# A change to a kernel

A Trainium2 kernel in Tile. Each change is traced through the code before it is run; then its result is given, and at the end why.

## The inputs

From the reference program:

~~~python
D_MODEL = 1024
BATCH = 1
SEQ = 2048
DEPTH = 2
DEC_BATCH = 8
DEC_SEQ = 8
PAST_LEN = 4096
PAGE_SIZE = 128
N_A = DEPTH // 2
N_B = DEPTH - N_A
D_RNN = D_MODEL
N_RNN_BLOCKS = 8
RNN_BLOCK = D_RNN // N_RNN_BLOCKS
CONV_W = 4
RGLRU_C = 8.0
N_HEADS = 16
HEAD_DIM = D_MODEL // N_HEADS
D_ATTN = N_HEADS * HEAD_DIM
Q_BLOCK = 128
EPS = 1e-6
kernel_name = "hawk_fox_yoco_step"
_drawn_inputs = setup_inputs
def setup_inputs(seed: int = 0) -> dict:
    key = jax.random.key(seed)
    ks = list(jax.random.split(key, 32))
    f32 = jnp.float32
    n_pages = PAST_LEN // PAGE_SIZE
    n_used = DEC_BATCH * n_pages
    n_pool = n_used + n_used // 4
    nrm = lambda k, s, sc: jax.random.normal(k, s, f32) * sc
    x_prompt = nrm(ks[0], (BATCH, SEQ, D_MODEL), 1.0)
    x_sample = nrm(ks[1], (DEC_BATCH, DEC_SEQ, D_MODEL), 1.0)
    b_f = jax.random.uniform(ks[2], (N_HEADS,), f32, 1.0, 6.0)
    cache_k = nrm(ks[3], (n_pool, PAGE_SIZE, N_HEADS, HEAD_DIM), 1.0)
    cache_v = nrm(ks[4], (n_pool, PAGE_SIZE, N_HEADS, HEAD_DIM), 1.0)
    cache_logf = jax.nn.log_sigmoid(nrm(ks[5], (n_pool, PAGE_SIZE, N_HEADS), 1.0) + b_f)
    state_rnn = nrm(ks[6], (N_A, DEC_BATCH, D_RNN), 0.5)
    state_conv = nrm(ks[7], (N_A, DEC_BATCH, CONV_W - 1, D_RNN), 1.0)
    page_table = jax.random.permutation(ks[8], n_pool)[:n_used].reshape(DEC_BATCH, n_pages).astype(jnp.int32)
    p_lam = jax.random.uniform(ks[9], (N_A, D_RNN), f32, 0.9, 0.999)
    return {
        "x_prompt": x_prompt,
        "x_sample": x_sample,
        "cache_k": cache_k,
        "cache_v": cache_v,
        "cache_logf": cache_logf,
        "state_rnn": state_rnn,
        "state_conv": state_conv,
        "page_table": page_table,
        "a_pre_norm": 1.0 + nrm(ks[10], (N_A, D_MODEL), 0.05),
        "a_post_norm": 1.0 + nrm(ks[11], (N_A, D_MODEL), 0.05),
        "a_w_in": nrm(ks[12], (N_A, D_MODEL, 2 * D_RNN), D_MODEL ** -0.5),
        "a_conv_w": nrm(ks[13], (N_A, CONV_W, D_RNN), CONV_W ** -0.5),
        "a_conv_b": nrm(ks[14], (N_A, D_RNN), 0.02),
        "a_w_ga": nrm(ks[15], (N_A, N_RNN_BLOCKS, RNN_BLOCK, RNN_BLOCK), RNN_BLOCK ** -0.5),
        "a_b_ga": nrm(ks[16], (N_A, D_RNN), 0.1),
        "a_w_gx": nrm(ks[17], (N_A, N_RNN_BLOCKS, RNN_BLOCK, RNN_BLOCK), RNN_BLOCK ** -0.5),
        "a_b_gx": nrm(ks[18], (N_A, D_RNN), 0.1),
        "a_lambda": jnp.log(p_lam) - jnp.log1p(-p_lam),
        "a_w_out": nrm(ks[19], (N_A, D_RNN, D_MODEL), D_RNN ** -0.5),
        "kv_norm": 1.0 + nrm(ks[20], (D_MODEL,), 0.05),
        "w_kv": nrm(ks[21], (D_MODEL, 2 * D_ATTN + N_HEADS), D_MODEL ** -0.5),
        "b_f": b_f,
        "b_pre_norm": 1.0 + nrm(ks[22], (N_B, D_MODEL), 0.05),
        "b_post_norm": 1.0 + nrm(ks[23], (N_B, D_MODEL), 0.05),
        "b_w_in": nrm(ks[24], (N_B, D_MODEL, 2 * D_ATTN), D_MODEL ** -0.5),
        "b_w_out": nrm(ks[25], (N_B, D_ATTN, D_MODEL), D_ATTN ** -0.5),
    }
def setup_inputs(seed=0):
    import zlib
    import numpy as np
    out = dict(_drawn_inputs(seed))
    spreads = {}
    factors = {}
    for name, (base, spread) in spreads.items():
        noise = np.random.default_rng([zlib.crc32(name.encode()), seed]).standard_normal(out[name].shape)
        drawn = base * np.exp(spread * noise) if base else spread * noise
        out[name] = __import__('jax').numpy.asarray(drawn.astype(out[name].dtype))
    for name, factor in factors.items():
        out[name] = (out[name] * factor).astype(out[name].dtype)
    return out
~~~

## The kernel

This version passes the check below. Parts that the changes do not touch are left out, as marked.

~~~python
from contextlib import ExitStack
from functools import partial
from itertools import islice
import concourse.bass as bass
import concourse.tile as tile
from concourse import mybir
from concourse.bass import ds
from concourse.masks import make_identity
from concourse._compat import with_exitstack
F32 = mybir.dt.float32
F32R = mybir.dt.float32r
I32 = mybir.dt.int32
# ... lines 13 to 17 left out
P = 128
D = 1024
KB = 8
SEQ = 2048
# ... lines 22 to 29 left out
WC = 256 + H
# ... lines 31 to 53 left out
class Turns:
    def __init__(self, nc, pattern):
        table = {"V": nc.vector, "G": nc.gpsimd, "A": nc.scalar}
        self.engines = [table[c] for c in pattern]
        self.i = 0
# ... lines 59 to 63 left out
ORDER = mybir.DependencyInfo(mybir.DependencyClass.NoSync, mybir.DependencyReason.DATA)
def f(ap):
    return ap.bitcast(F32)
@with_exitstack
def tile_hawk_fox(
    ctx: ExitStack,
    tc: tile.TileContext,
    x_prompt, x_sample, cache_k, cache_v, cache_logf, state_rnn, state_conv, page_table,
    a_pre_norm, a_post_norm, a_w_in, a_conv_w, a_conv_b, a_w_ga, a_b_ga, a_w_gx, a_b_gx,
    a_lambda, a_w_out, kv_norm, w_kv, b_f, b_pre_norm, b_post_norm, b_w_in, b_w_out,
    y_p, y_s, k_p, v_p, logf_p, rnn_p, conv_p, k_s, v_s, logf_s, rnn_s, conv_s,
):
    nc = tc.nc
    V, A, G, T, S = nc.vector, nc.scalar, nc.gpsimd, nc.tensor, nc.sync
    def cp(eng, out, in_):
        if eng is A:
            A.copy(out, in_)
        elif eng is G:
            G.tensor_scalar(out, in_, 1.0, 0.0, op0=ALU.mult, op1=ALU.add)
        else:
            V.tensor_copy(out, in_)
    def tt(eng, out, a, b, op):
        eng.tensor_tensor(out, a, b, op=op)
    place = {}
# ... lines 88 to 93 stand in the diff
        first = mms[0]().ins
        for d in after:
# ... lines 96 to 104 stand in the diff
    yp_flat = y_p.rearrange("o t d -> (o t) d")
    ks_flat = k_s.rearrange("b q h d -> (b q) (h d)")
    kp_flat = k_p.rearrange("o t h d -> (o t) (h d)")
    vs_flat = v_s.rearrange("b q h d -> (b q) (h d)")
    vp_flat = v_p.rearrange("o t h d -> (o t) (h d)")
    lfs_flat = logf_s.rearrange("b q h -> (b q) h")
    lfp_flat = logf_p.rearrange("o t h -> (o t) h")
    class SC:
        def __init__(self, i, t0, n, width):
            self.i, self.t0 = i, t0
            self.samp = NSAMP if i == 0 else 0
            self.cols = self.samp + n
            self.g0 = 0 if i == 0 else NSAMP + t0
            ng = -(-self.cols // width)
            nt = n // P
            edges = [0] + [self.samp + P * (nt * j // ng if i == 0 else -(-nt * j // ng)) for j in range(1, ng + 1)]
            self.groups = [(lo, hi - lo) for lo, hi in zip(edges, edges[1:])]
            self.mh = max(w for _, w in self.groups)
            self.tiles = [(0, NSAMP, True, 0)] if i == 0 else []
            self.tiles += [(self.samp + j, P, False, t0 + j) for j in range(0, n, P)]
    def super_chunks(sizes, width):
        assert sum(sizes) == SEQ
        return [SC(i, sum(sizes[:i]), n, width) for i, n in enumerate(sizes)]
    sca, scb = super_chunks(CHUNKS_A, 384), super_chunks(CHUNKS_B, 512)
# ... lines 129 to 131 left out
    for s in sca:
        s.oh, s.ol = ({c0: dt_(f"o{x}{s.i}_{c0}", [D, C]) for c0, C in s.groups} for x in "hl")
# ... lines 134 to 174 left out
    psum = {}
    def mmp(name="mm"):
        return psum["mm"].tile([P, 512], F32, name=name, tag="mm", bufs=4)
    def tpp(name="tp"):
        return psum["mm"].tile([P, 512], F32, name=name, tag="tp", bufs=2)
    small = ctx.enter_context(tc.tile_pool(name="small", bufs=4))
    def rsqrt(ss, m, scale, post=None, w=1):
# ... lines 182 to 184 left out
        for it in range(3):
# ... lines 186 to 191 left out
            if it == 2 and post is not None:
# ... lines 193 to 212 left out
    psum["mm"] = banks(lin, "mm0", 6)
    def prologue():
        with tc.tile_pool(name="pro", bufs=1, side="right") as pro:
# ... lines 216 to 227 left out
            for k in range(KB):
                T.transpose(tp[:, k * 43:(k + 1) * 43], rows[:, k * P:(k + 1) * P], ident[:43, :43])
# ... lines 230 to 244 left out
    def cache_sums(pro):
# ... lines 246 to 251 left out
        for b4 in range(2):
# ... lines 253 to 264 left out
            T.matmul(pre_ps[:, :H], lst[:, :], tot[:, :], start=True, stop=True)
# ... lines 266 to 281 left out
    class Later:
        def __init__(self):
            self.t, self.q = 0, []
        def after(self, d, fn):
            self.q.append((self.t + d, fn))
        def tick(self):
            self.t += 1
            due = [fn for t, fn in self.q if t <= self.t]
            self.q = [e for e in self.q if e[0] > self.t]
            for fn in due:
                fn()
        def flush(self):
            while self.q:
# ... lines 295 to 299 left out
    def mm3(ps, lh, ll, rh, rl, nk):
        for k in range(nk):
            T.matmul(ps, lh(k), rh(k), start=(k == 0), stop=False)
            T.matmul(ps, lh(k), rl(k), start=False, stop=False)
            T.matmul(ps, ll(k), rh(k), start=False, stop=(k == nk - 1))
    stage, wkeep = ExitStack(), ExitStack()
    wpool = {"st": sbuf(stage, "stage", "right"), "ns": 3}
    wkept = sbuf(wkeep, "slots")
    wslots = [(wkept, 0), (wkept, 1), (wkept, 2), (wpool["st"], 3)]
    def wtile(k):
        pool, i = wslots.pop(0)
        wslots.append((pool, i))
# ... lines 312 to 314 left out
    class Weights:
        def __init__(self, parts, g=None):
            self.parts, self.g = parts, g
            self.st, self.t = [], []
        def fetch(self):
# ... lines 320 to 325 left out
            self.st.append(st)
        def split(self):
            kh = len(self.t)
            wh, wl, st = (t[:, :, :self.w] for t in (*wtile(4), self.st[kh]))
            if self.g is None:
# ... lines 331 to 337 left out
            self.t.append((wh, wl))
        def ready(self):
            while len(self.t) < 2:
# ... lines 341 to 344 left out
        def h(self, lo, hi):
            return lambda k: self.t[k // 4][0][:, k % 4, lo:hi]
        def l(self, lo, hi):
            return lambda k: self.t[k // 4][1][:, k % 4, lo:hi]
    class Feed:
        def __init__(self, todo):
            self.todo = [Weights(*a) for a in todo]
        def fetch(self):
            free = wpool["ns"] - sum(len(w.st) - len(w.t) for w in self.todo)
            for w in self.todo:
                while free > 0 and len(w.st) < 2:
                    w.fetch()
                    free -= 1
        def split(self):
            w = self.todo[0] if self.todo else None
            if w and len(w.t) < len(w.st):
                w.split()
        def take(self):
            return self.todo.pop(0).ready()
    class Out:
        def __init__(self, src, slots):
            self.src, self.slots = src, slots
            self.raw, self.t = [], []
        def place(self, pool):
            self.pool = pool
            return self
        def fetch(self):
            j, q = divmod(len(self.raw), 4)
            if j < 2:
                raw = wpool["st"].tile([P, 4 * WC], F32, name="wst", tag="wst", bufs=wpool["ns"])[:, :1024].rearrange("p (k m) -> p k m", k=2)
                S.dma_start(raw[:, :, :], self.src[q * 256:(q + 1) * 256, j * 512:(j + 1) * 512].rearrange("(k p) m -> p k m", p=P))
                self.raw.append(raw)
        def split(self, n):
            while len(self.t) < n:
                i = len(self.t)
                if i < self.slots:
# ... lines 381 to 383 left out
                raw = self.raw[i]
                cp(A, wh, raw[:, :, :])
                tt(V, wl, raw[:, :, :], f(wh), ALU.subtract)
                self.t.append((wh, wl))
# ... lines 388 to 393 left out
    def alloc_groups(pool, s, lo, hi):
        return [alloc_x(pool, s.groups[g][1], g) for g in range(lo, hi)]
# ... lines 396 to 403 left out
    def turn(xt, m, xh, xl, col):
        for q in range(2):
            ps = tpp("tps")
            for k in range(4):
                T.transpose(ps[:, k * P:k * P + m], xt[:m, (q * 4 + k) * P:(q * 4 + k + 1) * P], ident[:m, :m])
            view = ps[:, :].rearrange("p (k t) -> p k t", k=4)[:, :, :m]
            evac_pair(xh[:, q * 4:q * 4 + 4, col:col + m], xl[:, q * 4:q * 4 + 4, col:col + m], view)
    class Norm0:
        def __init__(self, s, pool):
            self.s, self.pool = s, pool
            self.apreB = pool.tile([P, D], F32, name="apreB")
            self.xts, self.n = [], 0
            self.load(0)
            S.dma_start(self.apreB[:, :], a_pre_norm.broadcast_to([P, D]))
            for i in range(1, A0_BUFS):
                self.load(i)
        def load(self, i):
            if i < len(self.s.tiles):
# ... lines 422 to 424 left out
                self.xts.append(xt)
        def norm(self, n):
            todo = list(range(self.n, min(self.n + n, len(self.s.tiles))))
            self.n += len(todo)
            if not todo:
                return todo
            parts = small.tile([P, 2, 4], F32, name="sq8", tag="sq8")
            if self.s.tiles[todo[0]][2]:
                G.memset(parts[:, :, 0:1], 1.0)
            for k, i in enumerate(todo):
# ... lines 435 to 440 left out
            w = len(todo)
            tt(V, ss[:, :w], parts[:, 0, :w], parts[:, 1, :w], ALU.add)
            r = rsqrt(ss[:, :w], P, 1.0 / D, w=w)
            for k, i in enumerate(todo):
                m, xt = self.s.tiles[i][1], self.xts[i]
                V.scalar_tensor_tensor(xt[:m, :], xt[:m, :], r[:m, k:k + 1], self.apreB[:m, :], op0=ALU.mult, op1=ALU.mult)
            return todo
        def turned(self, xs, todo):
            while todo:
                for i in todo:
                    col, m, samp, tok = self.s.tiles[i]
                    g = max(g for g, (lo, _) in enumerate(self.s.groups) if lo <= col)
# ... lines 453 to 455 left out
                todo = self.norm(2)
                yield done
    def phase_a1(s, xs, a0, covered, feed, wk, out, then, begin):
        mh = s.mh
        sm = s.samp
        def front(n, c0, C, ups, us, up, W):
# ... lines 462 to 476 left out
            if s is sca[-1] and c0 == s.groups[-1][0]:
# ... lines 478 to 504 left out
        def scan(n, c0, C, a, w, ti, tg):
# ... lines 506 to 516 left out
            if s is sca[-1] and c0 == s.groups[-1][0]:
# ... lines 518 to 529 left out
        def decayed(tr, ti):
            n, c0, C, uc, uh, ul, tg, gh, gl = pend
            a, w = decay(n, c0, C, uc, tr, ti)
            ready.append((n, c0, C, a, w, ti, tg))
            if n == KB - 1:
                A.activation(w, w, AF.Sqrt, scale=0.25)
                scans.append(ready.pop())
            elif len(ready) == len(s.groups):
                w = ws.pop(n)
# ... lines 539 to 541 left out
        for n in range(KB):
# ... lines 543 to 550 left out
            for gi, (c0, C) in enumerate(s.groups):
                while covered < c0 + C:
# ... lines 553 to 579 left out
                if scans:
                    scan(*scans.pop(0))
# ... lines 582 to 594 left out
        scan(*scans.pop(0))
# ... lines 596 to 598 left out
        while scans:
            scan(*scans.pop(0))
    def states(s, pool):
        for st, cnt, done in ((st_s, 32, s.i == 0), (st_p, 4, s is sca[-1])):
            if not done:
                continue
            for j in range(2):
# ... lines 606 to 608 left out
                for k in range(4):
                    T.transpose(ps[:cnt, k * P:(k + 1) * P], st[:, j * 4 + k, :], ident[:, :])
# ... lines 611 to 617 left out
    def phase_a2(s, out, pool, put):
        lds, yps = {}, {}
        def load(i):
# ... lines 621 to 625 left out
            c0 = max(lo for lo, _ in s.groups if lo <= col)
            for lo, hi in ((0, 4), (4, KB)) if i < 2 else ((0, KB),):
                for t, d in ((oh, s.oh[c0]), (ol, s.ol[c0])):
                    S.dma_start(f(t[:, lo:hi, :m]), d[lo * P:hi * P, col - c0:col - c0 + m].rearrange("(k p) t -> p k t", p=P))
# ... lines 630 to 671 left out
        later.after(5, lambda: states(s, pool))
        for n, (i, j) in enumerate(jobs):
# ... lines 674 to 677 left out
            if j == 1:
                post(i)
                load(i + 2)
                later.after(3, lambda i=i: finish(i))
            yield 24 * 216
    def logf(s, pool):
# ... lines 684 to 698 left out
        for g0 in range(0, len(pts), 4):
            grp = pts[g0:g0 + 4]
            ps = tpp("lt")
            for j, (i, (col, m, samp, tok)) in enumerate(grp):
                T.transpose(ps[:H, j * P:(j + 1) * P], lf[:, i, :], ident[:, :])
# ... lines 704 to 720 left out
    def phase_b(s, x, feed, nk, early, order):
        def part(t, k, c0, n):
            return t[:, k, c0:c0 + n] if t.shape[1] == KB else t[:, c0 // P:(c0 + n) // P, k, :]
        xh, xl = (partial(part, t) for t in x)
        sm, nt = s.samp, len(s.tiles)
        with ExitStack() as es:
# ... lines 727 to 731 left out
            def keys(grp, cc, fb):
                w = len(grp) * P
                ps = tpp("kt")
                for j, (kf, tok) in enumerate(grp):
                    T.transpose(ps[:, j * P:(j + 1) * P], kf[:, fb * P:(fb + 1) * P], ident[:, :])
# ... lines 737 to 743 left out
            def token_major(kind, cc):
# ... lines 745 to 749 left out
                for i, (col, m, samp, tok) in enumerate(s.tiles):
# ... lines 751 to 765 left out
                    elif isk:
                        kfs.append((kf, tok))
                        if len(kfs) == 4 or i == nt - 1:
                            for fb in range(2):
                                later.after(2 + fb, lambda grp=kfs, cc=cc, fb=fb: keys(grp, cc, fb))
# ... lines 771 to 782 left out
            def feature_major(kind, cc):
                W = feed.take()
                for fb in range(2):
                    r = cc * 2 + fb
                    for c0, nn in s.groups:
# ... lines 788 to 807 left out
                        else:
# ... lines 809 to 811 left out
                            (A if s is scb[-1] and cc == 3 else S).dma_start(sg_d[r * P:(r + 1) * P, pt:pt + w], tg[:, so:nn])
# ... lines 813 to 825 left out
            for _ in forget:
                pass
    def sample_c(pool, lf):
# ... lines 829 to 836 left out
        T.matmul(ps[:H, :NSAMP], lf[:NSAMP, 0, :], lb[:, :], start=True, stop=True)
# ... lines 838 to 840 left out
    def drain(gen):
        for _ in gen:
# ... lines 843 to 846 left out
    class Side:
        def __init__(self, gen):
            self.gen, self.spent, self.live = gen, 0.0, True
        def upto(self, cost):
            while self.live and self.spent < cost:
# ... lines 852 to 863 left out
    known = set()
    def decode(es, turns, nraw, nktr, ahead):
# ... lines 866 to 868 left out
        G.affine_select(maskN[:, :], maskN[:, :], pattern=[[-1, DS]], compare_op=ALU.is_ge, fill=NEG, base=0,
                        channel_multiplier=1)
        qmask = pool.tile([P, DS], F32, name="qmask")
        V.tensor_reduce(qmask[:, :], ident[:, :].rearrange("p (a q) -> p q a", q=DS), axis=AX.X, op=ALU.add)
        rawn = pool.tile([P, 512], F32, name="rawn")
        G.memset(rawn[:, :], 0.0)
        pcs = [pool.tile([P, 64], F32, name=f"dpc{i}") for i in range(2)]
        for pc in pcs:
            G.memset(pc[:, :], 0.0)
        mx = pool.tile([P, P], F32, name="dmx")
        G.memset(mx[:, :], 0.0)
        mr = pool.tile([P, 16, DS], F32, name="dmr")
        G.memset(mr[:, :, :], 0.0)
        pn = pool.tile([32, 8, 32], F32, name="pn")
        G.memset(pn[:, :, :], 0.0)
        amask = pool.tile([P, 4], F32, name="amask")
        G.memset(amask[:, :], 0.0)
        for q in range(4):
            G.memset(amask[q * 32:(q + 1) * 32, q:q + 1], 1.0)
        sel = pool.tile([P, 64], F32, name="sel")
        tt(V, sel[:, :], ident[:, 0:64], ident[:, 64:128], ALU.add)
        qw = pool.tile([P, 4, 4, 32], F32, name="qw")
        last, qbs = [], {}
        def bank(name, tag="d"):
# ... lines 893 to 898 stand in the diff
            with ExitStack() as order:
                if len(last) >= 3:
                    order.enter_context(tc.issue_after(last[-3]))
# ... lines 902 to 907 stand in the diff
                page = cache[ds(regs[i], 1), :, hg * 8:(hg + 1) * 8, :]
                d = S.dma_start(raw[:, i, :], page.rearrange("o k h d -> (o k) (h d)"))
                came.append(d)
            last.append(d.ins)
            if ahead:
                place["S"] = d.ins
            return raw, came
        def new_rows(rows, b, hg):
            assert known >= {("k" if rows is ks_d else "v", hg * 2 + c) for c in range(2)}
            S.dma_start(rawn[:DS, :], rows[b * DS:(b + 1) * DS, hg * 512:(hg + 1) * 512])
            return rawn
        def fetch_q(b):
            qb = qbs[b] = pool.tile([P, 4, KB, DS], F32, name="qb", tag="qb")
            for a in range(4):
                S.dma_start(qb[a * 32:(a + 1) * 32], qs_d[b])
        def place_q(b, hg, pr):
            G.tensor_tensor(
                qw[:, pr].rearrange("p x (m q) -> p x m q", m=4),
                qbs[b][:, :, hg * 4 + pr, :].unsqueeze(2).to_broadcast([P, 4, 4, DS]),
                amask[:, :].unsqueeze(1).unsqueeze(3).to_broadcast([P, 4, 4, DS]), op=ALU.mult)
        class Turn:
            def __init__(self, it):
                self.b, self.hg = turns[it]
                self.next = turns[it + 1] if it + 1 < len(turns) else None
                self.dl, self.raws = Later(), []
# ... lines 933 to 935 left out
        def keys(t, xs):
            dl = t.dl
# ... lines 938 to 943 left out
                S.dma_start(t.cn[:, :, :], cn_d[hg * 8:(hg + 1) * 8, b * DS:(b + 1) * DS].unsqueeze(0).to_broadcast([DS, 8, DS]))
            def scores(g, pp, kt):
                sp = bank("dS", "d" if ahead or pp == 0 else "o")
                def score(h, x, a):
                    blk = (h * 2 + x) * 32
                    return T.matmul(sp[a * 32:(a + 1) * 32, h * P:(h + 1) * P], qw[:, pp * 2 + h // 2, h % 2 * 2 + x, :],
                                    kt[:, :, a, blk:blk + 32], start=(x == 0), stop=(x == 1))
                together([partial(score, h, x, a) for h in range(4) for x in range(2) for a in range(4)], beside=True)
                sv = t.sc[:, g * 4:(g + 1) * 4, pp * 4:(pp + 1) * 4, :].rearrange("p n h i -> p h n i")
                tt(V, sv, sp[:, :].rearrange("p (h n i) -> p h n i", h=4, n=4), sv, ALU.subtract)
                V.tensor_reduce(gmx[:, g, pp * 4:(pp + 1) * 4], sv, axis=AX.XY, op=ALU.max)
            def new_scores(raw):
                kx = (spare() if ahead else pool.tile([P, 512], F32, name="kx", tag="kx"))[:, :512]
                V.transpose(kx, raw[:, :])
                sp = bank("dS")
                def score(h, x):
                    blk = (h * 2 + x) * 32
                    return T.matmul(sp[:32, h * DS:(h + 1) * DS], qw[:, h // 2, h % 2 * 2 + x, :], kx[:, blk:blk + DS],
                                    start=(x == 0), stop=(x == 1))
                together([partial(score, h, x) for h in range(8) for x in range(2)])
                tt(V, t.cn[:, :, :], sp[:DS, :64].rearrange("p (h j) -> p h j", h=8), t.cn[:, :, :], ALU.subtract)
                tt(V, t.cn[:, :, :], t.cn[:, :, :], maskN[:, :].unsqueeze(1).to_broadcast([DS, 8, DS]), ALU.add)
                V.tensor_reduce(gmx[:DS, 2, :], t.cn[:, :, :], axis=AX.X, op=ALU.max)
# ... lines 967 to 981 stand in the diff
                    yield QK
        def softmax(t):
            dl = t.dl
            b, hg, gmx = t.b, t.hg, t.gmx
            if not ahead:
                t.raws = [pages(cache_v, b, hg, x) for x in range(2)]
# ... lines 988 to 993 stand in the diff
            m1 = pool.tile([8, DS], F32, name="dm1", tag="dm1")
            V.tensor_reduce(m1[:, :], mp[:8, :P].rearrange("h (a q) -> h q a", q=DS), axis=AX.X, op=ALU.max)
            V.tensor_scalar(mr[:8, :, :], m1[:, :].unsqueeze(1).to_broadcast([8, 16, DS]), -1.0, 0.0, op0=ALU.mult, op1=ALU.add)
            T.matmul(mp[:, P:P + 8], mr[:, :, :].rearrange("h a q -> h (a q)"), ident[:, :8], start=True, stop=True)
            nm = pool.tile([P, 8], F32, name="dnm", tag="dnm")
            V.tensor_copy(nm[:, :], mp[:, P:P + 8])
            if t.next and t.next[1] == 0:
                fetch_q(t.next[0])
            yield 3 * HOP
            ss = pool.tile([P, 2, 8], F32, name="dss", tag="dss")
            tt(V, t.cn[:, :, :], t.cn[:, :, :], nm[:DS, :].unsqueeze(2).to_broadcast([DS, 8, DS]), ALU.add)
            A.activation(pn[:DS, :, :DS], t.cn[:, :, :], AF.Exp)
            V.tensor_reduce(ss[:DS, 1, :], pn[:DS, :, :DS], axis=AX.X, op=ALU.add)
            for j in range(4):
                for h in (2 * j, 2 * j + 1):
                    A.activation(t.sc[:, :, h, :], t.sc[:, :, h, :], AF.Exp, bias=nm[:, h:h + 1], accum_out=ss[:, 0, h:h + 1])
                if t.next:
                    place_q(*t.next, j)
                yield HOP
            tt(V, ss[:DS, 0, :], ss[:DS, 0, :], ss[:DS, 1, :], ALU.add)
            dg = pool.tile([P, 8, DS], F32, name="ddg", tag="ddg")
            tt(V, dg[:, :, :], ss[:, 0, :].unsqueeze(2).to_broadcast([P, 8, DS]),
               qmask[:, :].unsqueeze(1).to_broadcast([P, 8, DS]), ALU.mult)
            sp = bank("dsum")
            T.matmul(sp[:, :64], ones[:, :], dg[:, :, :].rearrange("p h q -> p (h q)"), start=True, stop=True)
# ... lines 1019 to 1023 left out
            if ahead:
                for _ in range(4):
# ... lines 1026 to 1028 left out
            with paged() if ahead else ExitStack():
                for i in range(4):
                    S.dma_start(pd[:, :, i].rearrange("a l f -> l a f"), sy[i * 32:(i + 1) * 32].rearrange("p a x h q -> p a (x h q)"))
            S.dma_start(sx[:, :, :, :, :].rearrange("p i x h q -> p (i x h q)"), pd.rearrange("a l i f -> (a l) (i f)"))
            pt = pool.tile([32, 8, 32], F32, name="dpt", tag="dpt")
            V.transpose(pt[:, :, :].rearrange("p h x -> p (h x)"), pn[:, :, :].rearrange("p h x -> p (h x)"))
            pc = t.pc = pcs[(b * 2 + hg) % 2]
            A.copy(pc[:32, :].rearrange("p (h q) -> p h q", h=8), pt[:, :, :DS])
            t.sx = sx
        def values(t, xs):
            dl = t.dl
            b, hg, sx, pc = t.b, t.hg, t.sx, t.pc
            if xs[0] == 0:
                t.op = bank("dO", "o")
            op = t.op
            def products(i, raw, came):
                def mm(d, a):
                    c = ((i + d) % 2 * 2 + a) * 32
                    return T.matmul(op[c:c + 32, :256], sx[:, d, i // 4, a * 4:(a + 1) * 4, :].rearrange("p h q -> p (h q)"),
                                    raw[:, d, a * 256:(a + 1) * 256],
                                    start=(i + d < 2), stop=(i + d == NPG - 1))
                together([partial(mm, d, a) for d in range(4) for a in range(2)], came, True)
            def new_products(raw):
                for a in range(2):
                    T.matmul(op[a * 32:(a + 1) * 32, :256], pc[:, a * 32:(a + 1) * 32], raw[:, a * 256:(a + 1) * 256],
# ... lines 1054 to 1060 stand in the diff
                dl.tick()
# ... lines 1062 to 1069 stand in the diff
            sp = bank("dres")
            for pr in range(4):
                T.matmul(sp[:, pr * 16:(pr + 1) * 16], ob[:, pr % 2 * P:(pr % 2 + 1) * P], sel[:, pr * 16:(pr + 1) * 16],
                         start=True, stop=True)
            for h2 in range(2):
                hp = slice(h2 * 64, (h2 + 1) * 64)
                pv_ = sp[hp, :64].rearrange("p (r h q) -> p r h q", r=4, h=2)
                rv = t.rb[hp, :].rearrange("p (r h q) -> p r h q", r=4, h=2)
                tt(V, oTs[hp, hg * 4:(hg + 1) * 4, b * DS:(b + 1) * DS], pv_[:, :, h2, :], rv[:, :, h2, :], ALU.mult)
        def period(p, t, n):
            chain_ = softmax(t)
            if n:
                begin(n)
            for who, x in (("v", 5), ("k", 0), ("v", 6), ("k", 1), ("v", 7), ("k", 2), ("k", 3), ("v", 0), ("k", 4),
                           ("v", 1), ("k", 5), ("v", 2), ("k", 6), ("v", 3), ("k", 7), ("v", 4)):
                if (who, x) == ("v", 0):
                    yield from chain_
                if who == "k" and n:
                    yield from keys(n, [x])
                elif who == "v" and (t if x < 5 else p):
                    yield from values(t if x < 5 else p, [x])
                if x > 4 or who == "k" and x < 4:
                    yield from islice(chain_, 2)
        fetch_q(turns[0][0])
# ... lines 1094 to 1098 left out
        if ahead:
# ... lines 1100 to 1109 left out
    def attention(es):
# ... lines 1111 to 1124 left out
        kbs.append(pool.tile([P, SEQ], F32R, name="kbt1"))
# ... lines 1126 to 1157 left out
        loaded = set()
# ... lines 1159 to 1161 left out
        def load_keys(h):
            kb = kbs[h % 2]
            loaded.add(h)
            for lo, hi in halves(h):
                queue[0].dma_start(f(kb[0:64, lo:hi]), kd_d[h * HD:(h + 1) * HD, 1, lo:hi])
                queue[0].dma_start(f(kb[64:67, lo:hi]), nc_d[h, :, lo:hi])
        def load_head(h):
            hr = slice(h * HD, (h + 1) * HD)
            ka = pool.tile([P, SEQ], F32R, name="ka", tag="ka", bufs=2)
            for lo, hi in halves(h):
                queue[0].dma_start(f(ka[:, lo:hi]), kd_d[h * HD:(h + 1) * HD, :, lo:hi].rearrange("d x t -> (d x) t"))
# ... lines 1173 to 1183 left out
        def top(u, j, ck):
# ... lines 1185 to 1192 left out
            T.matmul(ps[:, :w], qb[0:96, j * P:(j + 1) * P], kb[0:96, ck * 512:ck * 512 + w], start=True, stop=True)
            if ck < qc:
                place["V"] = V.reduce_max(mx[:, j, ck:ck + 1], ps[:, :w], axis=AX.X).ins
# ... lines 1196 to 1198 left out
            if j == 3 and ck == qc:
                later.after(1, lambda: tops(u))
        def tops(u):
            h, qc = units[u]
            m = mrows[u % 2]
            V.tensor_reduce(m[:, :4], mxs.pop(u)[:, :, :qc + 1], axis=AX.X, op=ALU.max)
            def row():
                ps = ps3.tile([P, 512], F32, name="mps", tag="sx", bufs=3)
                T.transpose(ps[:, :P], m[:, :], ident[:, :])
                for j in range(4):
                    A.mul(qbs[u % NQ][96:100, j * P:(j + 1) * P], ps[:4, :P], less[:, j:j + 1])
            later.after(1, row)
        accs, a_l = [], Turns(nc, ADD)
        def finish(u, ops, acc):
# ... lines 1213 to 1222 left out
            accs.append((qc, acc))
            if len(accs) == 4 or h == H - 1:
                later.after(2, lambda todo=accs[:]: total(h2, sums, todo, h >= H - 2))
                accs.clear()
            if u >= len(units) - 4:
                later.after(5, lambda oT=[oTs_[qc]]: norm(pr, sums, qc, 1, oT))
            elif u % 8 == 7:
                later.after(5, lambda oT=[oTs_[c] for c in range(4)]: norm(pr, sums, 0, 4, oT))
        def total(h2, sums, todo, single):
            ps = ps3.tile([P, 512], F32, name="tot", tag="sx", bufs=3)
            for qc, acc in todo:
                T.matmul(ps[qc * 32:(qc + 1) * 32, :], ones[:, :32], acc[:, :], start=True, stop=True)
            cs = pool.tile([P, 512], F32, name="cs", tag="cs")
            rows = slice(0, P) if len(todo) == 4 else slice(qc * 32, (qc + 1) * 32)
            A.copy(cs[rows, :], ps[rows, :])
            if single:
                for qc, acc in todo:
# ... lines 1240 to 1243 left out
        def norm(pr, sums, q0, n, oT):
# ... lines 1245 to 1252 left out
            def gate(qc, sg):
                ps = ps3.tile([P, 512], F32, name="rp", tag="sx", bufs=3)
                T.matmul(ps[:, :], sel[:, qc, :], rr[:, :], start=True, stop=True)
# ... lines 1256 to 1260 left out
                if n == 4:
                    later.after(AFT, store)
                else:
                    store()
            def fetch(qc):
# ... lines 1266 to 1268 left out
                later.after(3, lambda: gate(qc, sg))
            for qc in range(q0, q0 + n):
                later.after((3 + 2 * (qc % 2) + (AFT + 7) * (qc // 2) if n == 4 else 2 * (qc - q0)), lambda qc=qc: fetch(qc))
        tasks = [(u, j, ck) for u, (h, qc) in enumerate(units) for j in range(4) for ck in range(qc + 1)]
        nks = [(qc + 1) * 4 for _, qc in units]
        start = [sum(nks[:u]) for u in range(len(units))]
        done = [0, 0, 0]
        def advance(tick):
# ... lines 1277 to 1281 left out
            while done[0] < min(need, len(tasks)):
                u, j, ck = tasks[done[0]]
                while done[1] <= min(u + 1, len(units) - 1):
# ... lines 1285 to 1293 left out
        load_low(1)
        queue[0] = S
        for _ in range(3):
            later.tick()
            yield 300
        ops = acc = None
        pair = []
        wide = [0]
        def scores_bank():
            if dec_done:
                wide[0] += 1
                if wide[0] % 2:
                    return psum["dec"].tile([P, 512], F32, name="st", tag="do"[wide[0] // 2 % 2], bufs=1)
            return ps3.tile([P, 512], F32, name="st", tag="st", bufs=2)
        lows = [2]
        def loads():
            while lows[0] < len(units):
                v = lows[0]
                if tick < (start[v - 2] if v < 4 else min(max(start[v - 2], start[v - 3] + AFT), start[v] - 3)):
                    break
                with paged():
                    load_low(v)
                lows[0] += 1
            h, k = divmod(tick, 40)
# ... lines 1318 to 1323 stand in the diff
                ka, kb = heads[h], kbs[h % 2]
                qa, qb = qas[u], qbs[u % NQ]
                lo = max(0, k - qc * 4) * P
                ks = slice(k * P, (k + 1) * P)
                ps = scores_bank()
                place["T"] = T.matmul(ps[:, lo:], ka[:, ks], qa[:, lo:], start=True, stop=False).ins
                T.matmul(ps[:, lo:], kb[:, ks], qb[:, lo:], start=False, stop=(k < qc * 4))
                if k >= qc * 4:
                    T.matmul(ps[:, lo:lo + P], identB[:, :], causal[:, :], start=False, stop=True)
                done[2] = u + (k == nks[u] - 1)
                if k == 0:
                    p = acc = pool.tile([P, 512], F32, name="acc", tag="acc", bufs=NACC)
                else:
                    p = pool.tile([P, 512], F32, name="p", tag="p", bufs=NP)
                pair.append((k, lo, p, A.activation(p[:, lo:], ps[:, lo:], AF.Exp)))
                def product(u=u, h=h, todo=pair, acc=acc, last=(k == nks[u] - 1)):
                    nonlocal ops
                    if todo[0][0] == 0:
                        ops = ops2[:, u % 2 * 256:u % 2 * 256 + 256]
                    def mm(k, lo, p, r):
                        a0 = (lo // P + 1 - r) // 2
# ... lines 1345 to 1352 stand in the diff
                    if last:
                        finish(u, ops, acc)
                if k % 4 == 3:
                    later.after(2, product)
                    pair = []
                before = done[0]
                advance(tick)
                tick += 1
                later.tick()
                if k + sum(nks[u - u % 4:u]) == 0 and h + 1 < H:
                    load_keys(h + 1)
                yield 4.1 * (512 - lo) * 0.42 + (done[0] - before) * 213
    lent, dec_done = {}, []
    rows = [(NSAMP, None, x1s_d[:, :], ys_flat)]
    rows += [(P, t, x1_d[t:t + P], yp_flat[t:t + P]) for t in range(SEQ - P, -1, -P)]
    proj = {}
    def project_ready(es):
        pool = sbuf(es, "projw", "right")
        proj["g"] = pool.tile([P, D], F32, name="bpostB")
        S.dma_start(proj["g"][:, :], b_post_norm.broadcast_to([P, D]))
        out = proj["out"] = Out(b_w_out[0], 0).place(pool)
        with ExitStack() as st:
            wpool["st"], wpool["ns"] = sbuf(st, "projs", "right"), 2
            out.fetch()
# ... lines 1377 to 1380 left out
    def project(es):
# ... lines 1382 to 1384 left out
        def gated_rows(i, og):
            m, t, res, _ = rows[i]
            if t is None:
# ... lines 1388 to 1390 left out
        def residual(i, x1):
            m, t, res, _ = rows[i]
# ... lines 1393 to 1417 left out
                     ps=lambda j: lent["psum"].tile([P, 512], F32, name="y", tag="st", bufs=2))]
        def part(i, fn, *names):
            if i < len(rows):
                fn(i, *(sets[i % 2][n] for n in names))
# ... lines 1422 to 1425 left out
        for i in range(len(rows)):
            b = sets[i % 2]
            yps = []
            for j in range(2):
                ps = b["ps"](j)
                out.product(ps, rows[i][0], j, b["oh"], b["ol"])
                yps.append(ps)
# ... lines 1433 to 1441 left out
    def b_in(order):
        todo = [([(0, src[:, c0 + c * 256:c0 + (c + 1) * 256])], g) for kind, c in order for src, c0, g in [b_cols[kind]]]
        todo[0][0].append((256, w_kv[:, 2 * D:]))
        return todo
# ... lines 1446 to 1458 left out
    def shared(parts, nk, early=False):
        with ExitStack() as es:
            i = parts[0][0].i
            wpool["st"], wpool["ns"] = sbuf(es, f"wb_{i}"), 1 if i == 0 else NS
            feed = Feed([w for *_, order in parts for w in b_in(order)])
# ... lines 1464 to 1467 left out
    def steps(gen, n):
        for _ in range(n):
            next(gen)
    es0, es1, xe0, te0, wo = (ExitStack() for _ in range(5))
    a00 = Norm0(sca[0], sbuf(es0, "a0_0", "right"))
    todo = a00.norm(2)
    out = Out(a_w_out[0], 4)
    x0, a2 = [], []
    def turn0():
        es0.close()
        a2.append(phase_a2(sca[0], out, sbuf(te0, "a2_0", "right"), lambda g: (*x0, g)))
        out.place(sbuf(wo, "wo_0", "right"))
    xs = []
    recur(sca[0], a00.turned(xs, todo), xs, 0, ExitStack(), out, turn0, lambda: next(a2[0]), prologue)
# ... lines 1482 to 1485 left out
    wslots[:] = [w for w in wslots if w[0] is wkept]
# ... lines 1487 to 1492 left out
    for make, name in ((lambda p: logf(scb[0], p), "z_0"), (cache_sums, "past")):
        with ExitStack() as es:
            for _ in make(sbuf(es, name, "right")):
# ... lines 1496 to 1506 left out
    todo = a01.norm(3)
# ... lines 1508 to 1510 left out
    a01 = a01.turned(xs, todo)
# ... lines 1512 to 1515 left out
    wslots.append((wst, 3))
# ... lines 1517 to 1520 left out
    def turn1():
        es1.close()
        a2.append(phase_a2(sca[1], out, sbuf(te1, "a2_1", "right"),
                           lambda g: (*(t[:, (g - lim) // P] for t in x1), 0) if g < end else (g - end,)))
        out.place(sbuf(wo, "wo_1", "right"))
# ... lines 1526 to 1529 left out
    wo.close()
    wslots[:] = [w for w in wslots if w[0] is wkept]
    def back():
        for j in range(4):
            for t, d in zip(x1, (xh_d, xl_d)):
                S.dma_start(f(t[:, j]), d[j])
        return x1
    gen = shared([(scb[1], lambda: x1, B_ENDS), (scb[2], back, B_ORDER)], 9)
    steps(gen, 6)
    te1.close()
    stage.close()
    dec, att, last = ExitStack(), ExitStack(), ExitStack()
    def beside():
        yield from decode(dec, turns[FIRST:], 4, 2, True)
        dec.close()
        dec_done.append(True)
        yield from project_ready(last)
    side = Side(beside())
    share = SHARE * (16 - FIRST) * TURN / (1024 / 128 * 24 * 4112 * 0.42 + 950000)
    side.along(gen, share)
    xe1.close()
    wkeep.close()
    lin.close()
    psum["att"] = banks(att, "psa", 6)
# ... lines 1554 to 1559 stand in the diff
    last.close()
_INS = ["x_prompt", "x_sample", "cache_k", "cache_v", "cache_logf", "state_rnn", "state_conv", "page_table",
        "a_pre_norm", "a_post_norm", "a_w_in", "a_conv_w", "a_conv_b", "a_w_ga", "a_b_ga", "a_w_gx", "a_b_gx",
        "a_lambda", "a_w_out", "kv_norm", "w_kv", "b_f", "b_pre_norm", "b_post_norm", "b_w_in", "b_w_out"]
_OUTS = [(1, 2048, 1024), (8, 8, 1024), (1, 2048, 16, 64), (1, 2048, 16, 64), (1, 2048, 16), (1, 1, 1024),
         (1, 1, 3, 1024), (8, 8, 16, 64), (8, 8, 16, 64), (8, 8, 16), (1, 8, 1024), (1, 8, 3, 1024)]
def build(inputs):
    import numpy as _np
    import concourse.bacc as _bacc
    import concourse.tile as _tile
    from concourse import mybir as _mybir
    nc = _bacc.Bacc("TRN2", target_bir_lowering=False, num_devices=1)
    arrays, args = {}, []
    for name in _INS:
        a = _np.ascontiguousarray(inputs[name])
        arrays[f"in_{name}_dram"] = a
        args.append(nc.dram_tensor(f"in_{name}_dram", a.shape, _mybir.dt.from_np(a.dtype), kind="ExternalInput").ap())
    for i, shape in enumerate(_OUTS):
        args.append(nc.dram_tensor(f"out_{i}_dram", shape, F32, kind="ExternalOutput").ap())
    with _tile.TileContext(nc, schedule_with_timeline_sim=True) as tc:
        tile_hawk_fox(tc, *args)
    return nc, arrays
def kernel(**inputs):
    from concourse.bass_utils import run_bass_kernel_spmd as _run
# ... lines 1584 to 1586 left out
~~~

## The check

Each version is built for the chip and then run in the instruction-level simulator with its race detector on. The run must end, and the outputs must be finite and agree with the reference within bounds. A version can fail by a data race, a semaphore race, a deadlock, NaN or inf, wrong values, a read of memory that it has not written, or a refusal by the build. The simulator fills memory that was never written with NaN and refuses most reads of bytes that still belong to an earlier tile. Tile gives a tile its slot at its first write; tiles of one tag take their slots in the order in which the code first writes them, while other ready work may be reordered; a deadlock over slots is found when the kernel is built.

## Change 1, to the kernel above

~~~diff
--- before.py
+++ after.py
@@ -88,6 +88,26 @@
     def behind(engine, ins):
         if engine in place:
             tc.add_manual_dep(ins, place[engine].name, ORDER)
+    class Runs:
+        def __init__(self):
+            self.q, self.open, self.slots = [], False, 0
+        def add(self, bank, slot, fn):
+            self.q.append((bank, slot, fn))
+            if not self.open:
+                self.force()
+        def force(self, n=0):
+            while len(self.q) > n:
+                self.q.pop(0)[2]()
+        def beside(self):
+            used = set()
+            while self.q and not (self.q[0][0] and self.q[0][0] in used):
+                used.add(self.q[0][0])
+                self.q.pop(0)[2]()
+        def slot(self, n):
+            self.slots += 1
+            while any(s is not None and s <= self.slots - n for _, s, _ in self.q):
+                self.q.pop(0)[2]()
+    runs = Runs()
     def paged():
         return tc.issue_after(place["S"]) if "S" in place else ExitStack()
     def together(mms, after=(), beside=False):
@@ -96,9 +116,11 @@
             tc.add_manual_dep(first, d.ins.name, SYNC)
         if beside:
             behind("T", first)
+        last = first
         with tc.high_priority(), tc.issue_after(first):
             for mm in mms[1:]:
-                mm()
+                last = mm().ins
+        return last
     xs_flat = x_sample.rearrange("b q d -> (b q) d")
     xp_flat = x_prompt.rearrange("o t d -> (o t) d")
     ys_flat = y_s.rearrange("b q d -> (b q) d")
@@ -893,6 +915,7 @@
             return psum["dec"].tile([P, 512], F32, name=name, tag=tag, bufs=1)
         def spare():
             if ahead:
+                runs.slot(nraw)
                 return pool.tile([P, 2048], F32, name="sy", tag="raw", bufs=nraw)
             return pool.tile([P, 4096], F32, name="sy", tag="ktr", bufs=nktr)[:, :2048]
         def pages(cache, b, hg, g):
@@ -902,6 +925,7 @@
                 regs = nc.values_load_multi_w_load_instructions(
                     pt1[0:1, b * NPG + g * 4:b * NPG + g * 4 + 4], engines=[SP], min_val=0, max_val=NPOOL - 1,
                     skip_runtime_bounds_check_because="the table was held between the first page and the last")[1]
+            runs.slot(nraw)
             raw = pool.tile([P, 4, 512], F32, name="raw", tag="raw", bufs=nraw)
             came = []
             for i in range(4):
@@ -967,15 +991,22 @@
             for x in xs:
                 g, n = divmod(x, 4)
                 if n == 0:
+                    runs.force(1)
                     t.kts = [pool.tile([P, 4, 4, 256], F32, name="ktr", tag="ktr", bufs=nktr) for _ in range(2)]
                 raw, _ = pages(cache_k, b, hg, x)
                 if x == (3 if ahead else 0):
                     fetch_c()
                     t.rown = new_rows(ks_d, b, hg)
                 for pp in range(2):
+                    if n == 0 and pp == 1:
+                        runs.force()
                     behind("V", V.transpose(t.kts[pp][:, n], raw[:, :, pp * 256:(pp + 1) * 256]).ins)
                     if n == 3:
-                        dl.after(1 + pp, lambda g=g, pp=pp, kt=t.kts[pp]: scores(g, pp, kt))
+                        run = partial(scores, g, pp, t.kts[pp])
+                        if runs.open:
+                            runs.add("d", None, run)
+                        else:
+                            dl.after(1 + pp, run)
                     if (g, n, pp) == (1, 0, 0):
                         new_scores(t.rown)
                     dl.tick()
@@ -988,6 +1019,7 @@
             while dl.q:
                 dl.tick()
                 yield HOP
+            runs.force()
             V.tensor_reduce(mx[:, :8], gmx[:, :, :].rearrange("p g h -> p h g"), axis=AX.X, op=ALU.max)
             mp = bank("dm")
             T.transpose(mp[:, :P], mx[:, :], ident[:, :])
@@ -1054,7 +1086,12 @@
                              start=False, stop=True)
             for x in xs:
                 raw, came = t.raws.pop(0) if t.raws else pages(cache_v, b, hg, x)
-                dl.after(2 if ahead and x == 0 else 1, lambda i=x * 4, raw=raw, came=came: products(i, raw, came))
+                slot = runs.slots
+                run = partial(products, x * 4, raw, came)
+                if runs.open and x > 1:
+                    runs.add(None, slot, run)
+                else:
+                    dl.after(2 if ahead and x == 0 else 1, partial(runs.add, None, slot, run))
                 if x == 5:
                     t.rown = new_rows(vs_d, b, hg)
                 yield 2 * PV
@@ -1062,8 +1099,9 @@
                 yield 2 * PV
             if xs[-1] < 7:
                 return
-            dl.after(1, lambda: new_products(t.rown))
             dl.flush()
+            runs.force()
+            new_products(t.rown)
             ob = pool.tile([P, 256], F32, name="ob", tag="ob")
             A.copy(ob[:, :], op[:, :256])
             yield PV
@@ -1318,6 +1356,7 @@
             if k == 16 and h + 1 < H:
                 with paged():
                     load_head(h + 1)
+        runs.open = True
         for u, (h, qc) in enumerate(units):
             for k in range(nks[u]):
                 loads()
@@ -1345,8 +1384,9 @@
                         return T.matmul(ops[r * HD:(r + 1) * HD, a0 * P:], vvs[h % 2][:, k, :],
                                         p[:, :].rearrange("p (a r c) -> p a r c", a=2, r=2)[:, a0:, r, :],
                                         start=(k == 0), stop=(last and k == todo[-1][0] - 1 + r))
-                    together([partial(mm, k, lo, p, r) for k, lo, p, _ in todo for r in range(2) if lo <= (2 + r) * P],
-                             [todo[-1][3]])
+                    place["T"] = together([partial(mm, k, lo, p, r) for k, lo, p, _ in todo for r in range(2) if lo <= (2 + r) * P],
+                                          [todo[-1][3]])
+                    runs.beside()
                     for k, lo, p, _ in todo:
                         if k:
                             tt(a_l(), acc[:, lo:], acc[:, lo:], p[:, lo:], ALU.add)
@@ -1554,6 +1594,8 @@
     cost = sum(4.1 * 0.42 * (512 - max(0, k - qc * 4) * P) + 213 for qc in range(4) for k in range(4 * qc + 4)) * H
     side.along(attention(att), ((16 - FIRST) * TURN - side.spent) / (cost * SPAN))
     place.clear()
+    runs.open = False
+    runs.force()
     side.upto(1e12)
     project(last)
     att.close()
~~~

### Trace

1. The diff, hunk by hunk.
 - `class Runs` is a FIFO of (bank, slot, fn) with `force`, `beside` and `slot`. One object `runs` starts closed.
 - `together` returns the last matmul's instruction.
 - `spare` (ahead branch) and `pages` call `runs.slot(nraw)` before a tile of tag `raw`.
 - `keys` adds `force(1)` at n == 0 and `force()` at n == 0, pp == 1. While open, `scores` runs go into the queue (reads tag `ktr` and `qw`, PSUM tag `d`).
 - `softmax` adds `runs.force()` before the reduce of `gmx`.
 - `values` queues `products` (reads `raw` and `sx`, writes the `o` bank). `new_products` is called directly after flush and force.
 - `attention` opens `runs`, moves `place["T"]` to the last product matmul and calls `runs.beside()`.
 - The tail closes `runs` and forces it.

2. Closed mode first: `add` appends, then `if not self.open: self.force()` runs the function at once. `scores` takes the old `dl.after(1 + pp, run)`. `products` takes `dl.after(..., partial(runs.add, ...))`, due at the same tick as before. The queue stays empty, so `slot` only counts. Emission in this mode is the old emission.

3. Can a queued `scores` lose its key tile? `nktr` is 2 in the ahead decode, and `t.kts` makes two tiles per group.
 - Trip k3: pp 0 and pp 1 queue S0 and S1, each partial holding its own old tile, so rebinding `t.kts` does no harm.
 - Trip k4: `force(1)` emits at least S0. If a product stood last, S1 would go as well.
 - Pp 0 writes the new `kts[0]`, taking the slot whose reader S0 is already in the code.
 - Before pp 1's `V.transpose`, `force()` emits S1, and only then is the new `kts[1]` first written.
 - Trip k7 queues the second group. The next k0 meets the same two forces.
 Every reader precedes in code the write that needs its slot, so `runs.force()` at pp == 1 closes it.

4. `new_scores` runs at (1, 0, 0), with S1 possibly still queued. It takes `bank("dS")`, and S1 takes its own bank inside `scores` when it is emitted. Tag `d` has one buffer, and the two follow in emission order. The old code also ran `new_scores` at pp 0 and S1 in the following tick, so this order is unchanged.

5. Does `qw` change under a queued `scores`? `place_q(*t.next, j)` overwrites `qw` for the next turn inside `softmax(t)`, after `runs.force()`, which emits all of t's scores. Scores of n are queued from k3 on. Deferral only moves them later than `place_q` for n, and the next overwrite stands behind the next softmax's force. `gmx` and `t.sc` are read by softmax behind the same force.

6. Raw slots, with `nraw` = 4. Let v0's page have number s.
 - v0 is held by `dl.after(2, ...)`, and the tick inside v0 is the first of two.
 - k4's page is s+1, the `kx` spare is s+2, v1's page is s+3.
 - v1's tick makes both due, so v0 and then v1 enter the queue in that order.
 - k5's page makes `slots` = s+4. The test `s <= self.slots - n` holds for v0, which is emitted before the tile that may need its slot.
 - v2 is s+5, which forces nothing of v1 (s+3). k6 is s+6, and v3 is s+7, which pops v1.
 - Later trips repeat this: v5 at s', k0 s'+1, v6 s'+2, k1 s'+3, v7 s'+4. v5 leaves at that point at the latest, and softmax's spares only bring that forward.
 Could v0 be missed while still in `dl`? Only four tiles (s to s+3) are made before it enters the queue, so none wants its slot yet. Lines 1019 to 1023 and 1026 to 1028 are left out; the printed `spare` counts for itself.

7. Order within the output bank: `start=(i + d < 2)` must come first in each column group, and `new_products` with `stop=True` last. v0 and v1 enter through the tick in order, v2 to v7 join at the tail, and `pop(0)` keeps FIFO. At v7, `dl.flush()`, `runs.force()`, `new_products(t.rown)` gives all eight pages and then the new rows. No start can clear a partial sum late.
 If `open` turns true between a `dl.after` and its tick, the partial still calls `add` in turn.

8. `rawn` is one tile with several uses. It is loaded from `vs_d` at v5 and read by `new_products` at v7. It is loaded from `ks_d` at k3, after v7 in the period's order, and read at k4 by an unqueued `new_scores`. Both reads remain before the next load in the code, so Tile's tracking covers them.

9. Does `beside()` emit into the middle of another use of bank `d`? It runs when attention's `product` runs, between yields of the decode generator.
 - For `mp`, everything from `T.transpose` to `V.tensor_copy(nm...)` lies before one yield.
 - `dres` has no yield within it either.
 - `dsum` has its matmul printed, but its readers lie in lines 1019 to 1023, left out. Even with a yield there, the scores matmul would wait for the release, and the reader on another engine does not depend on that matmul. The printed lines show no cycle.
 `used` permits one `d` run per call; `None` entries are falsy and pass freely.

10. Deadlock through the new edges: a queued run's first matmul is tied by `behind("T", first)` to the last matmul of the preceding product group. That matmul depends on the exp at `todo[-1][3]` and its own operands, all earlier in code. A raw DMA waits for the release of an earlier tile of its tag, and the product of every V page four or more back is already emitted by step 6. `paged()` ties attention loads to an earlier page DMA. All these edges point backwards in code, including `came`, whose DMAs were recorded at the page load. `issue_after(last[-3])` does too, and `runs.slot` stands outside its `with`.

11. Hardware rules for moved matmuls: operands, column tiles and banks are those of the old calls. The Trainium skill's PSUM page says colliding engines on one bank × quadrant raise an error and that clearing covers the whole bank on the quadrants written. `ops`, `o` and `d` are separate tiles, and Tile serializes same-bank pairs of engines. `scores` and its evacuation remain one function.

12. Python names: `last` in `together` is local and set for one-element lists. `product` has its own parameter `last`, evaluated when its list is built. `runs` is defined before any generator starts. Queued functions never call `runs.slot`, since only `new_scores` uses `spare`, so popping does not re-enter.

13. The end: the last turn's v7 forces before `dec.close()`, so no run outlives its pool or the `d`/`o` tiles that `scores_bank` takes after `dec_done`. If attention ends first, `place.clear()`, `runs.open = False`, `runs.force()` emit the remainder, and the closed mode of step 2 follows. `place` is empty by then, so `behind` adds nothing.

14. Weighing: no wrong order appears in the printed lines. The riskiest new access is a queued `scores` reading an old `ktr` tile while its successor is made, closed by `runs.force()` before the pp == 1 transpose. Next is a queued product's raw page, closed by `s <= self.slots - n`. What remains is a slot cycle or a yield in left-out lines. The forecast is that the version passes.

Verdict before the run: it passes the check (chance of passing: 82 in 100).

### Result

The version passed the check.

## Why change 1 passed

A near version read memory that it had not written, or went out of bounds:

~~~text
RuntimeError: Attempt to read data for psum tensor dO_20698 (id: 738) accessed memory that's potentially conflicting with
  - dO_19387 (line 915, id: 607)
~~~

From that version to this one:

~~~diff
--- before.py
+++ after.py
@@ -1089,5 +1089,5 @@
                 slot = runs.slots
                 run = partial(products, x * 4, raw, came)
-                if runs.open and x:
+                if runs.open and x > 1:
                     runs.add(None, slot, run)
                 else:
~~~

The place most easily broken is the order in which `products` first reaches a turn's `dO` bank. Only page group 0 opens it: `start=(i + d < 2)` is true just for x = 0 with d = 0 and 1, and with a = 0 and 1 that covers the four 32-partition blocks. Every other product accumulates.

Group 0 is deferred by `dl.after(2 if ahead and x == 0 else 1, ...)`. Its first tick comes in v0 and its second in v1. In the near version, `if runs.open and x:` sends v1 straight into `runs` before that second tick, so v1 stands ahead of v0. Its matmuls, all with start false, are then the first to touch the new bank. An accumulating matmul counts as a read where the bit is set and it adds, and the bytes still belonged to the previous turn's tile: the message names `dO_20698` against `dO_19387`. It names no instruction, so v1's matmul as the reader is likely.

With `if runs.open and x > 1:`, v1 also goes through `dl`. Both fall due at one tick, `due` keeps list order, and `self.q.pop(0)` keeps it onward. The PSUM page says a matmul without `first_mm` adds wherever the bit is set, and a later `first_mm` clears the bits of its bank and quadrants. On a chip the near order would likely lose v1's products (not run).

The trace in hindsight. Step 7 decided it: "v0 and v1 enter through the tick in order, v2 to v7 join at the tail". Step 6's slot count recounts correctly, s to s+3 before v0 is queued and s+7 popping v1.
Step 4's "so this order is unchanged" is false: S1 follows `new_scores` only if still queued at k4, and `runs.beside()` may emit it earlier. That is harmless, since each takes its own `dS` tile.
Step 12's "only new_scores uses spare" rests on left-out lines and clashes with step 6's "softmax's spares". Step 12's "evaluated when its list is built" is false as well: the list holds only partials, and `stop=(last and ...)` is evaluated when `mm` is called. That is harmless, since `mm` closes over the parameter of its own `product` call. Step 10's tie to "the last matmul of the preceding product group" holds for runs that `runs.beside()` emits. A run emitted by `force` or `slot` may instead be tied to the latest score matmul that set `place["T"]`, which is also earlier in code. Step 9's `dsum` readers and step 13's last turn rest on left-out lines too. The pass settles these doubts for the simulator and the build, but for nothing on the chip.

To carry over. When accumulating matmuls move from a delay list to a queue, list the order in which each group enters it, and check that the group with `start` true enters first, above all where its delay is longer than its neighbour's.
